# A change to a kernel

A Trainium2 kernel in raw Bass. Each change is traced through the code before it is run; then its result is given, and at the end why.

## The inputs

From the reference program:

~~~python
D_MODEL = 2048
BATCH = 1
SEQ = 512
DEPTH = 2
DEC_BATCH = 8
DEC_SEQ = 8
PAST_LEN = 2048
PAGE_SIZE = 128
D_A = D_MODEL // 2
HD_A = 64
N_Q_A = D_A // HD_A
N_KV_A = 4
GROUP_A = N_Q_A // N_KV_A
WINDOW = 128
D_B = D_MODEL // 2
DK_B = 128
DV_B = 128
H_B = D_B // DV_B
D_QKV_B = 2 * H_B * DK_B + H_B * DV_B
DN_CONV = 4
DN_CHUNK = 64
D_C = D_MODEL
CF_CONV = 31
N_EVEN = (DEPTH + 1) // 2
N_ODD = DEPTH // 2
D_IN_EVEN = N_Q_A * HD_A + 2 * N_KV_A * HD_A + D_A + D_QKV_B + 2 * H_B + D_B
D_IN_ODD = 3 * D_C
EPS = 1e-6
kernel_name = 'hybrid_swa_gdn_conformer_step'
_drawn_inputs = setup_inputs
def setup_inputs(seed: int = 0) -> dict:
    key = jax.random.key(seed)
    ks = jax.random.split(key, 24)
    f32 = jnp.float32
    def nrm(k, shape, scale):
        return jax.random.normal(k, shape, f32) * scale
    buf = min(WINDOW, PAST_LEN)
    dt = jnp.exp(jax.random.uniform(ks[12], (N_EVEN, H_B), f32, math.log(1e-3), math.log(1e-1)))
    return {
        'x_prompt': nrm(ks[0], (BATCH, SEQ, D_MODEL), 1.0),
        'x_sample': nrm(ks[1], (DEC_BATCH, DEC_SEQ, D_MODEL), 1.0),
        'cache_win_k': nrm(ks[2], (N_EVEN, DEC_BATCH, buf, N_KV_A, HD_A), 1.0),
        'cache_win_v': nrm(ks[3], (N_EVEN, DEC_BATCH, buf, N_KV_A, HD_A), 1.0),
        'state_dn': nrm(ks[4], (N_EVEN, DEC_BATCH, H_B, DK_B, DV_B), 0.1),
        'state_dn_conv': nrm(ks[5], (N_EVEN, DEC_BATCH, DN_CONV - 1, D_QKV_B), 1.0),
        'state_cf_conv': nrm(ks[6], (N_ODD, DEC_BATCH, CF_CONV - 1, D_C), 1.0),
        'norm_gain': 1.0 + nrm(ks[7], (DEPTH, D_MODEL), 0.02),
        'w_in_even': nrm(ks[8], (N_EVEN, D_MODEL, D_IN_EVEN), D_MODEL ** -0.5),
        'w_out_even': nrm(ks[9], (N_EVEN, D_A + D_B, D_MODEL), (D_A + D_B) ** -0.5),
        'attn_sinks': nrm(ks[10], (N_EVEN, N_Q_A), 0.5),
        'dn_conv_w': nrm(ks[11], (N_EVEN, DN_CONV, D_QKV_B), DN_CONV ** -0.5),
        'dn_a_log': jnp.log(jax.random.uniform(ks[13], (N_EVEN, H_B), f32, 1.0, 16.0)),
        'dn_dt_bias': dt + jnp.log(-jnp.expm1(-dt)),
        'dn_norm_gain': 1.0 + nrm(ks[14], (N_EVEN, DV_B), 0.02),
        'w_in_odd': nrm(ks[15], (N_ODD, D_MODEL, D_IN_ODD), D_MODEL ** -0.5),
        'w_out_odd': nrm(ks[16], (N_ODD, D_C, D_MODEL), D_C ** -0.5),
        'cf_conv_w': nrm(ks[17], (N_ODD, CF_CONV, D_C), CF_CONV ** -0.5),
        'cf_conv_b': nrm(ks[18], (N_ODD, D_C), 0.02),
        'cf_ln_gain': 1.0 + nrm(ks[19], (N_ODD, D_C), 0.02),
        'cf_ln_bias': nrm(ks[20], (N_ODD, D_C), 0.02),
        'final_norm_gain': 1.0 + nrm(ks[21], (D_MODEL,), 0.02),
    }
def setup_inputs(seed=0):
    import zlib
    import numpy as np
    out = dict(_drawn_inputs(seed))
    spreads = {}
    factors = {'attn_sinks': 32.622,
     'dn_norm_gain': 7.064,
     'cf_conv_b': 4.439,
     'cf_ln_gain': 31.198,
     'cf_ln_bias': 30.246,
     'final_norm_gain': 7.609}
    for name, (base, spread) in spreads.items():
        noise = np.random.default_rng([zlib.crc32(name.encode()), seed]).standard_normal(out[name].shape)
        drawn = base * np.exp(spread * noise) if base else spread * noise
        out[name] = jnp.asarray(drawn.astype(out[name].dtype))
    for name, factor in factors.items():
        out[name] = (out[name] * factor).astype(out[name].dtype)
    return out
~~~

## The kernel

This version passes the check below. Parts that the changes do not touch are left out, as marked.

~~~python
from contextlib import ExitStack
import numpy as np
import concourse.bass as bass
from concourse import mybir
F32 = mybir.dt.float32
F32R = mybir.dt.float32r
ALU = mybir.AluOpType
ACT = mybir.ActivationFunctionType
AX_X = mybir.AxisListType.X
P = 128
D = 2048
KT = D // P
NB, NT = 8, 8
SEQ = 512
NC = SEQ // P
NS = NB * NT
HP, HS = SEQ // 2, NS // 2
HALF = HP + HS
TOK = 2 * HALF
# ... lines 20 to 28 left out
N_HEAD, N_KV, N_Q, N_ZA = 1, 1 + 4 * H, 5 + 4 * H, 13 + 4 * H
N_OUT0 = N_ZA + 8
N_VG = N_OUT0 + KT
N_Z1 = N_VG + 2 * KT
N_OUT1 = N_Z1 + KT
# ... lines 34 to 57 left out
        self.sem, self.names, self.index = sem, names, {n: i for i, n in enumerate(names)}
# ... lines 59 to 62 left out
        self.sem, self.k = sem, 0
# ... lines 64 to 71 left out
IN_BLOCKS = range(FIRST, 5)
# ... lines 73 to 97 left out
SD = counts(["kg", "ssum", "vs", "dmask", "dmask2", "Mt", "Mtb", "attn", "mc", "solve", "Xt"]
# ... lines 99 to 101 left out
SP_ = counts(["gB", "nrm", "rn", "bn", "bp", "B"] + [f"vx{h}" for h in range(H)]
# ... lines 103 to 106 left out
SATT_ACT = {2: ["last"], 3: ["last_out"], 8: ["exp"], 12: ["turned"], 17: ["v_new0"], 23: ["v_new1"]}
# ... lines 108 to 124 left out
def by_slot(order, after):
    plan, last = {}, 0
    for n in order:
        last = max(last, _at[after[n]])
        plan.setdefault(last, []).append(n)
    return plan
# ... lines 131 to 137 stand in the diff
SATT_DVE = {5: "bias", 10: "prob", 14: "turned_new", 20: "out0", 26: "out1"}
POOL_PLAN = {0: ["scalars", "gB"], 3: ["nrm", "rn", "bn", "bp"], 4: ["B"], 7: ["L3"], 8: ["L4"]}
POOL_PLAN |= {PE_AT[f"a{l - 2}"] + 1: [f"L{l}"] for l in range(5, LEVELS)} | {30: ["f1", "f2", "f3", "f4", "f5"]}
# ... lines 141 to 144 left out
ZRING = 7
# ... lines 146 to 151 left out
SUMS_START, SUMS_VG, SUMS_MEAN, SUMS_LN, SUMS_END = 1, 3, 5, 6, 7
SCALED = (0, 0, 2 * KT)
SCALED_END = 4 * KT
# ... lines 155 to 161 stand in the diff
                y, win_k, win_v, dn_out, dnc_out, cf_out, cfs_out, swk_out, swv_out, sdn_out):
    x1_dram = nc.dram_tensor("x1_scratch", (KT, P, TOK), F32, kind="Internal").ap()
    with ExitStack() as ctx:
        def sb(name, shape, dt=F32):
            return ctx.enter_context(nc.sbuf_tensor(name, shape, dt))
        def sem(name):
            return ctx.enter_context(nc.semaphore(name))
        act_hi = sb("act_hi", [P, KT, TOK], F32R)
        act_lo = sb("act_lo", [P, KT, TOK], F32R)
        full = sb("full", [P, KT, TOK])
# ... lines 172 to 184 left out
        def halves(ap):
            return ap.rearrange("p (a c) -> p a c", a=2)
# ... lines 187 to 261 left out
        w_used = sem("w_used")
        acc_free = [sem("acc_free0"), sem("acc_free1")]
# ... lines 264 to 278 left out
        out_small, vnew_stored, dnc_stored = sem("out_small"), sem("vnew_stored"), sem("dnc_stored")
        prep, prep_pe, prep_act = sem("prep"), sem("prep_pe"), sem("prep_act")
        s0_in = [sem(f"s0_in{i}") for i in range(4)]
# ... lines 282 to 287 stand in the diff
        vtok_pe, vtok_done = sem("vtok_pe"), sem("vtok_done")
        scores, biased, exped, probs = sem("scores"), sem("biased"), sem("exped"), sem("probs")
        turned, turned_out, weighed, attn_out = sem("turned"), sem("turned_out"), sem("weighed"), sem("attn_out")
# ... lines 291 to 297 stand in the diff
        zz_tanh = sem("zz_tanh")
        centred, ln_sq, ln_aff, ln_tanh, y_done = (sem("centred"), sem("ln_sq"), sem("ln_aff"), sem("ln_tanh"),
                                                   sem("y_done"))
        ln_scaled = sem("ln_scaled")
        fin_stored = sem("fin_stored")
        n_small = 10
        finals = [(x1_stored, 16 * X1_STORES), (state_out, 16 * H), (dnc_stored, 16), (out_small, 16 * n_small),
                  (vnew_stored, 32), (cf_stored, 32 * KT), (fin_stored, 32 * KT)] \
# ... lines 306 to 314 left out
        zs_samp = arena[:, 10988:11500].rearrange("p (k a c) -> p k a c", k=8, a=2)
# ... lines 316 to 348 left out
        sqb = [arena[:, 0:TOK], arena[:, TOK:2 * TOK]]
        res = [arena[:, 2 * TOK:3 * TOK], arena[:, 3 * TOK:4 * TOK]]
        ssq, rstd = arena[:, 4 * TOK:5 * TOK], arena[:, 5 * TOK:6 * TOK]
        rstd_ps = mean_ps = gp[:, 0:2, 0:HALF]
# ... lines 353 to 368 left out
        zring = [arena[:, o + (2 + i) * TOK:o + (3 + i) * TOK] for i in range(ZRING)]
# ... lines 370 to 379 left out
        def _(sp):
            def weights(n, first=False):
                for half in range(2):
                    if not first:
                        sp.wait_ge(wlo_done, 2 * (n - N_HEAD) + half - 1)
                    sp.dma_start(w_raw[:, half, :], wt[n - N_HEAD, :, half * 1024:(half + 1) * 1024]) \
                        .then_inc(raw_in[half], 16)
            for a in range(2):
                for i in range(8):
                    if a == 0 and i == 1:
                        sp.dma_start(par[:], param).then_inc(par_in, 16)
                        sp.dma_start(wab, w_ab.rearrange("p (k c) -> p k c", c=32)).then_inc(wab_in, 16)
                    sp.dma_start(full[:, 2 * i:2 * i + 2, token_half(a)],
                                 x[2 * i:2 * i + 2, :, token_half(a)].rearrange("k p t -> p k t")).then_inc(x_in[a][i], 16)
                if a == 0:
                    sp.dma_start(ident, const[:, C_ID:C_ID + P]).then_inc(ident_in, 16)
                    weights(N_HEAD, first=True)
            sp.dma_start(cst[:, C_TRI:N_CONST], const[:, C_TRI:N_CONST]).then_inc(cst_in, 16)
            sp.dma_start(dnc[:, :, 1:9, :], dn_prev).then_inc(prev_in, 16)
            for n in range(N_HEAD + 1, N_Q):
                weights(n)
            def sampled_state(h):
                if h == 0:
                    sp.wait_ge(dve_h.sem, dve_h.at("y", H - 1))
                    sp.wait_ge(state_out, 16 * H)
                    sp.wait_ge(dnc_stored, 16)
                if h == 2:
                    sp.wait_ge(samp_dve, SD["Xt"])
                if h >= 4:
                    sp.wait_ge(sdn_stored[h % 4], 16)
                sp.dma_start(s0[h % 4], state_in[h].rearrange("p (b d) -> p b d", b=NB)).then_inc(s0_in[h % 4], 16)
# ... lines 411 to 414 left out
            for n in range(N_Q + 5, N_ZA + 1):
                weights(n)
            for s in sdn_stored:
                sp.wait_ge(s, 16 * (H // 4))
            sp.wait_ge(ys_done, 1)
            sp.dma_start(kc, k_cache.rearrange("r p b t -> p r b t")).then_inc(kc_in, 16)
            sp.dma_start(vc, v_cache.rearrange("p (b d) -> p b d", b=NB)).then_inc(vc_in, 16)
            for n in range(N_ZA + 1, N_OUT0):
                weights(n)
            def out_section(n0, source):
# ... lines 425 to 431 stand in the diff
                for j in range(2):
                    sp.dma_start(res[j], source[j]).then_inc(res_in[j], 16)
                for i in range(0, KT // 2 - 1):
                    for j in range(2):
                        weights(2 * i + (n0 + 2 + j))
                        sp.wait_ge(acc_free[1 - j], i + ((n0 + j) // 2 + 1))
                        sp.dma_start(res[j], source[2 * i + 2 + j]).then_inc(res_in[j], 16)
            out_section(N_OUT0, x)
            for i in range(0, KT // 2):
                for b in range(2):
                    weights(4 * i + (N_VG + 2 * b))
                    weights(4 * i + (N_VG + 2 * b + 1))
                    sp.wait_ge(u_free[b], i + 1)
                    sp.dma_start(u_s[b][:, :, 0:CP], cf_prev[2 * i + b]).then_inc(uprev_in[b], 16)
            for n in range(N_Z1, N_OUT1):
                weights(n)
            out_section(N_OUT1, x1_dram)
            for a, first, step in ((0, 0, 1), (1, 1, 2)):
                for k in range(first, KT, step):
                    sp.wait_ge(scaled, SCALED_END + KT * a + k + 1)
                    sp.dma_start(y[k][:, token_half(a)], full[:, k, token_half(a)]).then_inc(fin_stored, 16)
            for s, v in finals:
# ... lines 454 to 460 stand in the diff
                if e == 0 and not (isinstance(m, int) and m == 0):
                    pe.wait_ge(acc_free[s], m)
                for k in (2 * e, 2 * e + 1):
                    wk = slice(k * P, (k + 1) * P)
                    for j, (w, a) in enumerate(((w_hi, act_hi), (w_hi, act_lo), (w_lo, act_hi))):
                        for i in range(2):
                            ins = pe.matmul(acc[:, s, i, 0:HALF], w[:, s, wk], a[:, k, i * HALF:(i + 1) * HALF],
# ... lines 468 to 476 stand in the diff
                pe.wait_ge(acc_free[s], m)
                order = split_order(turn)
                for step in range(KT + LOW_LAG[turn]):
                    for low, pos in ((False, step), (True, step - LOW_LAG[turn])):
# ... lines 481 to 488 left out
                        for j, (w, a) in enumerate([(w_hi, act_lo)] if low else [(w_hi, act_hi), (w_lo, act_hi)]):
                            for i in range(2):
                                ins = pe.matmul(acc[:, s, i, 0:HALF], w[:, s, wk], a[:, k, i * HALF:(i + 1) * HALF],
                                                start=(not low and pos == 0 and j == 0), stop=(low and pos == KT - 1))
                ins.then_inc(w_used, 2)
            def sum_channels(source):
                for i in range(2):
                    ins = pe.matmul(gp[:, i, 0:HALF], ones, source[:, i * HALF:(i + 1) * HALF],
# ... lines 497 to 512 left out
            def half_sums(turn, a):
# ... lines 514 to 516 left out
                channel_sums(sqb[1], False, True, HALF_CHUNKS[a]).then_inc(norm_sum, 1)
            def half_tile(n, a, between=()):
                m, s = n // 2, n % 2
                for k in range(KT):
                    if a == 0 and k % 8 == 0:
                        pe.wait_ge(wlo_done, 2 * (n - N_HEAD) + k // 8 + 1)
                    if a == 0 and k == 0:
                        pe.wait_ge(acc_free[s], m)
# ... lines 525 to 528 left out
                    if a == 1 and k % 8 == 7:
                        ins.then_inc(w_used, 1)
# ... lines 531 to 535 left out
            def half_part(turn, n, a, low, between=()):
                m, s = n // 2, n % 2
                for k in range(KT):
                    wk = slice(k * P, (k + 1) * P)
                    if low:
# ... lines 541 to 543 left out
                        if a == 1 and k % 8 == 7:
                            ins.then_inc(w_used, 1)
                    else:
                        if a == 0 and k % 8 == 0:
                            pe.wait_ge(wlo_done, 2 * (n - N_HEAD) + k // 8 + 1)
                        if a == 0 and k == 0 and m:
                            pe.wait_ge(acc_free[s], m)
# ... lines 551 to 568 left out
            def start_sums(a):
# ... lines 570 to 574 left out
                channel_sums(ssq, True, True, HALF_CHUNKS[a], gp[:, a, HALF:]).then_inc(norm_sum, 1)
# ... lines 576 to 604 left out
            def head_step(it, kb, name):
# ... lines 606 to 638 left out
                elif name[0] == "x":
# ... lines 640 to 643 left out
                    if l < LEVELS - 1:
                        for c in range(NC):
                            for h_ in diagonal:
                                a_ = a1_d[:, c, :] if l in IN_BLOCKS else a1[:, c, h_]
# ... lines 648 to 699 left out
            def samp_step(name, h=None):
# ... lines 701 to 728 left out
                elif name in ST_PIECES:
                    g, piece = h, ST_PIECES.index(name)
                    i, first = piece // 2, piece % 2 * (NB // 2)
# ... lines 732 to 736 left out
                    dst = gp[:, 2, i * P:(i + 1) * P].rearrange("p (s t) -> p s t", s=2)
# ... lines 738 to 775 left out
            def att_scores(u):
                r, c, jj = u // 8, (u // 2) % 4, u % 2
                n = N_Q + 4 * r + 3
                pe.wait_ge(acc_free[n % 2], n // 2 + 1)
# ... lines 780 to 863 left out
                    att_weigh(u - 1)
            for t in range(16):
# ... lines 866 to 872 stand in the diff
                        for name, h in SAMP_PLAN[slot]:
                            samp_step(name, h)
# ... lines 875 to 878 left out
                    elif slot - SATT0 in SATT_PLAN:
# ... lines 880 to 882 left out
                        elif name == "last":
# ... lines 884 to 886 left out
            def out_section(n0, turn):
                first_tile(n0, turn)
                assert n0 % 2 == 1
                for n in range(n0 + 1, n0 + KT - 2):
                    tile_of(n // 2, n % 2)
                norm = NORM_VG if turn == 1 else NORM_END
                half_tile(n0 + KT - 2, 0)
                half_tile(n0 + KT - 1, 0)
                half_tile(n0 + KT - 2, 1, ((3, lambda: half_sums(turn, 0)),
                                           (9, lambda: spread_roots(norm, HALF_CHUNKS[0]))))
                half_tile(n0 + KT - 1, 1)
            out_section(N_OUT0, 1)
# ... lines 899 to 905 left out
            for i in range(0, KT - 1):
                tile_of(i + (N_VG + 2) // 2, (N_VG + 2) % 2)
                tile_of(i + (N_VG + 3) // 2, (N_VG + 3) % 2)
            def z_tiles(first, last):
                for n in range(N_Z1 + first, N_Z1 + last):
                    tile_of(n // 2, n % 2)
# ... lines 912 to 918 left out
            channel_sums(sqb[1], False, True).then_inc(norm_sum, 1)
            tile_of((N_Z1 + 6) // 2, (N_Z1 + 6) % 2)
            spread_roots(NORM_LN)
# ... lines 922 to 928 stand in the diff
        @block.scalar
        def _(act):
            def copy(out, in_, scale=1.0):
                return act.activation(out, in_, ACT.Copy, scale=scale)
            def split_hi(m, s, half):
                act.wait_ge(raw_in[half], 32 * m + 16 * s)
                if not (isinstance(m, int) and m == 0):
                    act.wait_ge(w_used, 4 * m + (2 * s - 3 + half))
# ... lines 937 to 940 left out
                    split_hi(m + s, 1 - s, e // 4)
            def tile_done(m, s):
# ... lines 943 to 950 stand in the diff
                    act.wait_ge(scaled, SCALED[turn] + KT * a + k + 1)
                    copy(act_hi[:, k, token_half(a)], full[:, k, token_half(a)]).then_inc(ahi_done, 1)
            def start_square(a, first, last):
                th = token_half(a)
                for k in range(first, last):
# ... lines 956 to 974 left out
            copy(halves(ab_t[:, SEQ:TOK]), gp[:, 2:4, HP:HALF]).then_inc(ab_copied, 1)
            def head_act(it, kb, name):
# ... lines 977 to 985 left out
                elif name[0] == "A":
                    l = int(name[1])
                    act.wait_ge(pe_h.sem, pe_h.at(f"a{l}", it))
                    a_ = gp[:, 1, 0:NC * HP2].rearrange("p (c t) -> p c t", t=HP2)
# ... lines 990 to 1005 left out
            def evacuate_qkv(hp, j):
# ... lines 1007 to 1012 left out
                copy(cin_s[:, :, 3:3 + NT].rearrange("p (a b) t -> p a b t", a=2),
                     acc[:, s, :, HP:HALF].rearrange("p a (b t) -> p a b t", t=NT)).then_inc(acc_free[s], 1)
# ... lines 1015 to 1017 left out
            def z_gate(hp):
                tile_done(2 * hp + 2, 0)
                act.wait_ge(conv_silu, 3 * hp + 3)
                act.activation(halves(conv_t), acc_of(0), ACT.Tanh, scale=0.5).then_inc(z_tanh, 1)
# ... lines 1022 to 1036 left out
            def evacuate_kv(j):
                tile_done((N_KV + j) // 2, (N_KV + j) % 2)
                if j == 0:
                    act.wait_ge(conv_silu, 3 * H)
                    act.wait_ge(acc_free[0], 2 * H + 1)
                    act.wait_ge(last_taken, 3 * H)
                    act.wait_ge(pe_h.sem, pe_h.at("o_chan", H - 2))
                copy(halves(kv[:, j, :]), acc_of((N_KV + j) % 2)).then_inc(acc_free[(N_KV + j) % 2], 1)
# ... lines 1045 to 1069 left out
            def query(j):
# ... lines 1071 to 1076 left out
                copy(full[:, j, :].rearrange("p (a c) -> p a c", a=2), acc_of((N_Q + j) % 2)) \
                    .then_inc(acc_free[(N_Q + j) % 2], 1)
# ... lines 1079 to 1130 left out
            for t in range(16):
                n = N_Q + t
                for e in range(8):
# ... lines 1134 to 1137 left out
                    if slot == 1:
                        act.wait_ge(w_used, 2 * N_Q)
                        copy(halves(kv[:, 3, :]), acc_of(0)).then_inc(acc_free[0], 1)
# ... lines 1141 to 1144 left out
                    if e == 4 and t > 8:
                        tile_done((n - 1) // 2, (n - 1) % 2)
                        if t > 9:
                            act.wait_ge(acc_free[n % 2], (n - 2) // 2 + 1)
                        act.activation(halves(za_t), acc_of((n - 1) % 2), ACT.Tanh, scale=0.5).then_inc(z_tanh, 1)
# ... lines 1150 to 1157 left out
                    else:
                        for name in SATT_ACT.get(slot - SATT0, ()):
                            if name == "last":
# ... lines 1161 to 1172 left out
                            elif name[0:5] == "v_new":
                                act.wait_ge(sa_pe, SAP[name])
                                if name == "v_new0":
                                    act.wait_ge(out_small, 16 * n_small)
                                if name == "v_new1":
                                    act.wait_ge(sa_pe, SAP["weigh0"])
                                    act.wait_ge(vnew_stored, 16)
# ... lines 1180 to 1185 stand in the diff
            def out_section(n0, turn):
                def post(j, jp, first=False):
                    if isinstance(j, int):
                        act.wait_ge(acc_free[(n0 + j) % 2], (n0 + j) // 2 + 1)
                    if not first:
                        act.wait_ge(sq_summed, SUM_BASE[turn] + j - 1)
# ... lines 1192 to 1202 stand in the diff
                    n = n0 + j
                    split_hi((n + 1) // 2, (n + 1) % 2, 0)
                    split_hi((n + 1) // 2, (n + 1) % 2, 1)
                    post(j - 1, (j - 1) % 2, first=True)
                for i in range(0, KT // 2 - 2):
                    for b in range(2):
                        n = n0 + 3 + b
                        for half in range(2):
                            split_hi(i + (n + 1) // 2, (n + 1) % 2, half)
                        act.wait_ge(acc_free[1 - b], i + ((n0 + 2 + b) // 2 + 1))
                        post(2 * i + 2 + b, b)
                post_half(n0, turn, KT - 2, 0)
                post_half(n0, turn, KT - 1, 0)
            def post_half(n0, turn, j, a):
# ... lines 1217 to 1219 left out
                else:
                    act.wait_ge(acc_free[(n0 + j) % 2], (n0 + j) // 2 + 1)
                th = token_half(a)
                act.activation(sqb[j % 2][:, th], full[:, j, th], ACT.Square).then_inc(sq_done, 1)
                if turn == 1:
                    act.dma_start(x1_dram[j][:, th], full[:, j, th]).then_inc(x1_stored, 16)
# ... lines 1226 to 1237 left out
            def gate(m, s, j, b, first=False):
                act.wait_ge(w_used, 4 * m + (2 * s + 2))
                if not first:
                    act.wait_ge(acc_free[0], j + N_VG // 2)
                act.activation(halves(tg[b]), acc_of(s), ACT.Sigmoid).then_inc(acc_free[1], 1)
            def taps(j, b, part):
                act.wait_ge(acc_free[0], j + (N_VG // 2 + 2))
# ... lines 1245 to 1272 left out
            def z_tanh_(j):
                act.wait_ge(w_used, 2 * (N_Z1 + j + 1))
                if j >= ZRING:
                    act.wait_ge(y_done, j - ZRING + 1)
                act.activation(halves(zring[j % ZRING]), acc_of((N_Z1 + j) % 2), ACT.Tanh, scale=0.5) \
                    .then_inc(zz_tanh, 1)
            def affine(k):
                act.wait_ge(ln_scaled, k + 1)
                act.activation(full[:, k, :], full[:, k, :], ACT.Identity, scale=lg[:, k:k + 1],
                               bias=lb[:, k:k + 1]).then_inc(ln_aff, 1)
                act.wait_ge(ln_aff, k + 1)
                if k >= 2:
                    act.wait_ge(y_done, k - 1)
                act.activation(sqb[k % 2], full[:, k, :], ACT.Tanh).then_inc(ln_tanh, 1)
            for t in range(KT + 1):
                n = N_Z1 + t
# ... lines 1289 to 1291 left out
                if t == 0:
# ... lines 1293 to 1295 left out
                    z_tanh_(0)
                    taps(KT - 1, 1, 1)
                if 1 < t < KT:
                    z_tanh_(t - 1)
                for k in LN_SQ.get(t, ()):
                    act.wait_ge(centred, k + 1)
# ... lines 1302 to 1314 stand in the diff
            for k in range(0, KT, 2):
                act.wait_ge(scaled, SCALED_END + KT + k + 1)
                act.dma_start(y[k][:, token_half(1)], full[:, k, token_half(1)]).then_inc(fin_stored, 16)
            act.wait_ge(fin_stored, 32 * KT)
        @block.vector
        def _(dve):
# ... lines 1321 to 1324 left out
            def tt(out, a, b, op):
                return dve.tensor_tensor(out, a, b, op)
            def stt(out, a, scalar, b, op0, op1):
                return dve.scalar_tensor_tensor(out=out, in0=a, scalar=scalar, in1=b, op0=op0, op1=op1)
# ... lines 1329 to 1332 left out
            ADD, SUB, MUL = ALU.add, ALU.subtract, ALU.mult
# ... lines 1334 to 1340 left out
            def act_lo_even(turn, k):
                dve.wait_ge(ahi_done, HI_BASE[turn] + split_order(turn).index(k) + 1)
                tt(act_lo[:, k, :], full[:, k, :], act_hi[:, k, :].bitcast(F32), SUB).then_inc(alo_even, 1)
            def token_norm(norm, sums):
                dve.wait_ge(norm_sum, sums)
                ts(ms6, gp[:, 3, 0:6], 1.0 / D, EPS, MUL, ADD).then_inc(var_ready, 1)
                dve.wait_ge(root, norm + 1)
                dve.tensor_copy(r6_wide, per_row(r6, P)).then_inc(root_wide, 1)
            def half_variance(norm, sums, a):
                dve.wait_ge(norm_sum, sums)
                bank, lo = (a, HALF + 3 * a) if norm - a == NORM_START else (3, 3 * a)
                ts(ms6[:, 3 * a:3 * a + 3], gp[:, bank, lo:lo + 3], 1.0 / D, EPS, MUL, ADD).then_inc(var_ready, 1)
# ... lines 1353 to 1355 left out
            def half_scale(gain, a, k):
                dst = full[:, k, token_half(a)]
                stt(dst, dst, par[:, gain + k:gain + k + 1], rstd_ps[:, a, :], MUL, MUL).then_inc(scaled, 1)
# ... lines 1359 to 1362 left out
            def start_sum(a, first, last):
                th = token_half(a)
                for k in range(first, last):
# ... lines 1366 to 1368 left out
                    else:
                        dve.wait_ge(sq_used, KT * a + k)
                        tt(ssq[:, th], ssq[:, th], sqb4[k % 4][:, th], ADD).then_inc(sq_used, 1)
# ... lines 1372 to 1403 left out
            tt(halves(ab_t[:, SEQ:TOK]), halves(ab_t[:, SEQ:TOK]), rstd_ps[:, :, HP:HALF], MUL).then_inc(ab_out, 1)
            chan = lambda k: gates[:, :, k, :].rearrange("p h c -> p c h")
            def gate_inputs():
# ... lines 1407 to 1415 left out
                stt(xm, xa, -1.0, xa, MUL, ALU.min).then_inc(prep, 1)
# ... lines 1417 to 1440 left out
            def conv_tap(hp, kb, j, tap):
                if tap == 0:
                    m, s = 2 * hp + (1 + j) // 2, (1 + j) % 2
                    dve.wait_ge(acc_free[s], m + 1)
# ... lines 1445 to 1449 left out
                a_, b_ = cin_p[:, tap:tap + SEQ], cin_s[:, :, tap:tap + NT]
# ... lines 1451 to 1467 left out
            def z_product(hp):
                dve.wait_ge(z_tanh, hp + 1)
                stt(halves(full[:, 8 + hp, :]), halves(conv_t), 1.0, acc_of(0), ADD, MUL).then_inc(acc_free[0], 1)
# ... lines 1471 to 1488 left out
            def head_dve(it, kb, name):
# ... lines 1490 to 1576 left out
                else:
                    pe_at("o_chan")
                    dve.wait_ge(acc_free[0], 2 * it + 3)
                    dst = halves(full[:, 8 + it, :])[:, :, 0:HP]
# ... lines 1581 to 1607 left out
            def samp_dve_step(name):
                pe_at = lambda n: dve.wait_ge(samp_pe, SPE[n])
                own = lambda n: dve.wait_ge(samp_dve, SD[n])
# ... lines 1611 to 1681 left out
            def samp_out():
                dve.wait_ge(samp_pe, SPE["o_chan"])
                for a_ in range(2):
                    dst = full[:, 8:16, a_ * HALF + HP:(a_ + 1) * HALF]
# ... lines 1686 to 1715 left out
            def za_product(i):
# ... lines 1717 to 1721 left out
                dst = halves(full[:, i, :])[:, :, 0:HP]
                stt(dst, halves(za_t)[:, :, 0:HP], 0.5, dst, MUL, MUL)
                dve.tensor_copy(zs_samp[:, i], halves(za_t)[:, :, HP:HALF]).then_inc(acc_free[n % 2], 1)
            def samp_att(name):
                if name == "bias":
                    dve.wait_ge(sa_pe, SAP["scores"])
                    for i_, nb in enumerate((3, 3, 2)):
                        stt(prob_s[:, 3 * i_:3 * i_ + nb, :],
                            gp[:, i_, 0:136 * nb].rearrange("p (b t) -> p b t", b=nb), 0.125,
                            per_group(cst[:, C_WIN:C_WIN + W + NT], nb), MUL, ADD).then_inc(sa_dve, 1)
                    own("bias2")
                    dve.tensor_reduce(amax_s, prob_s, AX_X, ALU.max).then_inc(sa_dve, 1)
                    own("max")
                    sink = par[:, P_SINKS:P_SINKS + 1]
                    ts(amax_s, amax_s, sink, None, ALU.max).then_inc(sa_dve, 1)
                    own("max2")
                    ts(nmax_s, amax_s, -1.0).then_inc(sa_dve, 1)
                    own("neg")
                    ts(dsink_s, nmax_s, sink, None, ADD).then_inc(sa_dve, 1)
                elif name == "prob":
                    dve.wait_ge(sa_act, SAA["exp"])
                    tt(esum_s, esum_s, dsink_s, ADD).then_inc(sa_dve, 1)
                    own("den")
                    dve.reciprocal(esum_s, esum_s).then_inc(sa_dve, 1)
                    own("inv")
# ... lines 1747 to 1750 left out
                else:
                    r = int(name[3])
                    dve.wait_ge(sa_pe, SAP[f"weigh{r}"])
                    for a_ in range(2):
# ... lines 1755 to 1760 stand in the diff
                for e in range(8):
                    slot = 8 * t + e
                    for name in SAMP_DVE.get(slot, ()):
# ... lines 1764 to 1770 left out
                        if phase == 2:
                            att_probs(u)
                    elif slot - SATT0 in SATT_DVE:
# ... lines 1774 to 1796 stand in the diff
                dve.wait_ge(ahi_done, HI_BASE[turn] + KT)
                dve.wait_ge(alo_odd, LO_BASE[turn] + KT // 2)
                for j in (1, 2):
                    n = n0 + j
# ... lines 1801 to 1803 left out
                for i in range(0, KT // 2 - 2):
                    for b in range(2):
                        n = n0 + 3 + b
# ... lines 1807 to 1809 left out
                add_half(n0, turn, KT - 2, 0)
                add_half(n0, turn, KT - 1, 0)
            def add_half(n0, turn, j, a):
                n, th = n0 + j, token_half(a)
# ... lines 1814 to 1816 left out
                else:
                    dve.wait_ge(w_used, 2 * n + 2)
                tt(full[:, j, th], acc[:, n % 2, a, 0:HALF], res[j % 2][:, th], ADD) \
                    .then_inc(half_added if a == 0 else acc_free[n % 2], 1)
# ... lines 1821 to 1823 left out
            dve.wait_ge(x1_stored, 16 * KT)
# ... lines 1825 to 1843 left out
            dve.wait_ge(x1_stored, 16 * X1_STORES)
# ... lines 1845 to 1855 left out
            def glu(j, b, rnd):
                dve.wait_ge(w_used, 4 * j + (4 * (N_VG // 2 + 1) + 2))
                dve.wait_ge(acc_free[1], j + (N_VG // 2 + 1))
                dve.wait_ge(u_free[b], rnd + 1)
                tt(halves(u_p[b][:, CP:CP + SEQ]), acc[:, 0, :, 0:HP], halves(tg[b])[:, :, 0:HP], MUL)
                tt(u_s[b][:, :, CP:CP + NT].rearrange("p (a b) t -> p a b t", a=2),
                   acc[:, 0, :, HP:HALF].rearrange("p a (b t) -> p a b t", t=NT),
                   halves(tg[b])[:, :, HP:HALF].rearrange("p a (b t) -> p a b t", t=NT), MUL).then_inc(acc_free[0], 1)
            def conv_taps(j, b, rnd, taps):
                for k in taps:
                    wk = cfw[:, j, k:k + 1]
                    c_ = (c_s, c_o)[k % 2]
                    if k == 0:
                        dve.wait_ge(acc_free[0], j + (N_VG // 2 + 2))
# ... lines 1870 to 1913 left out
            for half in range(2):
                split_lo((N_Z1 + 1) // 2, (N_Z1 + 1) % 2, half)
            def z_gate(t):
                dve.wait_ge(zz_tanh, t)
                zr = zring[(t - 1) % ZRING]
                s = (N_Z1 + t - 1) % 2
                stt(halves(zr), halves(zr), 1.0, acc_of(s), ADD, MUL).then_inc(acc_free[s], 1)
            conv_taps(KT - 1, 1, KT // 2 - 1, range(0, 22))
            for half in range(2):
                split_lo((N_Z1 + 2) // 2, (N_Z1 + 2) % 2, half)
            conv_taps(KT - 1, 1, KT // 2 - 1, range(22, CF))
            z_gate(1)
            combine(KT - 1, 1)
# ... lines 1927 to 1934 stand in the diff
                    split_lo((n + 1) // 2, (n + 1) % 2, 0)
                    split_lo((n + 1) // 2, (n + 1) % 2, 1)
                if t == 3:
# ... lines 1938 to 1941 left out
                    for k in range(KT):
                        tt(halves(full[:, k, :]), halves(full[:, k, :]), mean_ps, SUB).then_inc(centred, 1)
                if t == 6:
                    token_norm(NORM_LN, SUMS_LN)
                if t == 7:
# ... lines 1947 to 1954 stand in the diff
                    fence()
                    dve.wait_ge(acc_free[(N_Z1 + k) % 2], (N_Z1 + k) // 2 + 1)
                    stt(full[:, k, :], full[:, k, :], 0.5, zring[k % ZRING], MUL, MUL).then_inc(y_done, 1)
            out_section(N_OUT1, 3)
            for a in range(2):
# ... lines 1960 to 1962 left out
                for k in range(KT):
                    half_scale(P_GF, a, k)
                    if a == 0 and k == 5:
                        add_half(N_OUT1, 3, KT - 2, 1)
                if a == 0:
                    add_half(N_OUT1, 3, KT - 1, 1)
        @block.gpsimd
        def _(pool):
# ... lines 1971 to 1974 left out
            def tt(out, a, b, op=ALU.mult):
                return pool.tensor_tensor(out, a, b, op)
# ... lines 1977 to 1985 left out
            pool.memset(mhalf[:, 0:8], -0.5).then_inc(acc_free[0], 1)
            pool.memset(mhalf[:, 8:16], -0.5).then_inc(w_used, 2)
# ... lines 1988 to 1996 left out
            def sum_half(turn, a):
# ... lines 1998 to 2000 left out
                tt(ssq[:, th], ssq[:, th], sqb[0][:, th], ALU.add).then_inc(sq_summed, 1)
# ... lines 2002 to 2026 left out
            def take_last(hp, j):
                m, s = 2 * hp + (1 + j) // 2, (1 + j) % 2
                pool.wait_ge(acc_free[s], m + 1)
# ... lines 2030 to 2032 left out
            def head_pool(it, name):
                own = lambda n: pool.wait_ge(pool_h.sem, pool_h.at(n, it))
# ... lines 2035 to 2102 left out
            def samp_pool_step(name):
                own = lambda n: pool.wait_ge(samp_pool, SP_[n])
# ... lines 2105 to 2155 left out
            pool.dma_start(win_v, v_tok[:, NC - 1].rearrange("p r d -> p (r d)")).then_inc(out_small, 16)
            pool.wait_ge(kc_in, 16)
            for r in range(2):
                pool.dma_start(win_k[r], kv[:, 2 * r, blk(NC - 1):blk(NC - 1) + P]).then_inc(out_small, 16)
                pool.dma_start(swk_out[r, :, :, 0:W - NT], kc[:, r, :, NT:W]).then_inc(out_small, 16)
                for a_ in range(2):
                    pool.dma_start(swk_out[r, :, 4 * a_:4 * a_ + 4, W - NT:W],
                                   kv[:, 2 * r, a_ * HALF + HP:(a_ + 1) * HALF].rearrange("p (b t) -> p b t", t=NT)) \
                        .then_inc(out_small, 16)
            pool.wait_ge(vc_in, 16)
            pool.dma_start(swv_out[0:W - NT], vc[NT:W].rearrange("p b d -> p (b d)")).then_inc(out_small, 16)
# ... lines 2167 to 2295 left out
    def tiles(w, first=0):
# ... lines 2297 to 2356 left out
~~~

## The check

Each version is built for the chip and then run in the instruction-level simulator with its race detector on. The run must end, and the outputs must be finite and agree with the reference within bounds. A version can fail by a data race, a semaphore race, a deadlock, NaN or inf, wrong values, a read of memory that it has not written, or a refusal by the build. The simulator fills memory that was never written with NaN and refuses most reads of bytes that still belong to an earlier tile.

## Change 1, to the kernel above

~~~diff
--- before.py
+++ after.py
@@ -131,7 +131,7 @@
 SAMP_DVE, SAMP_ACT = by_slot(SD, _after), by_slot(SA, _aact)
 LN_SQ = {3: range(0, 6), 4: range(6, 12), 5: range(12, 16)}
 LN_Y = {7: (0, 1), 8: (2, 3), 9: (4, 5), 10: (6, 7), 11: (8, 9)} | {k + 2: (k,) for k in range(10, 13)}
-LN_Y |= {15: (13, 14), 16: (15,)}
+LN_Y |= {15: (13, 14)}
 SAD = counts(["bias0", "bias1", "bias2", "max", "max2", "neg", "sub", "den", "inv", "prob", "turned_new",
               "out0", "out1"])
 SAA = counts(["exp", "turned", "v_new0", "v_new1"])
@@ -155,7 +155,7 @@
 EARLY = 3
 X1_STORES = KT + 2
 def split_order(turn):
-    return [(k + 8) % KT for k in range(KT)] if turn == 1 else list(range(KT))
+    return [*range(6), *range(8, KT), 6, 7] if turn == 1 else list(range(KT))
 def blk(c):
     return (c // 2) * HALF + (c % 2) * P
 def hybrid_step(nc, x, wt, w_ab, const, param, dn_prev, state_in, k_cache, v_cache, cf_prev,
@@ -282,6 +282,7 @@
         sdn_stored = [sem(f"sdn_stored{i}") for i in range(4)]
         ys_done = sem("ys_done")
         gated, halved = sem("gated"), sem("halved")
+        act_used, half_y = sem("act_used"), sem("last_y_without_gate")
         samp_pe, samp_dve = sem("samp_pe"), sem("samp_dve")
         samp_act, samp_pool = sem("samp_act"), sem("samp_pool")
         kc_in, vc_in = sem("kc_in"), sem("vc_in")
@@ -291,7 +292,7 @@
         q_samp_put = sem("q_samp_put")
         sa_pe, sa_dve, sa_act = sem("sa_pe"), sem("sa_dve"), sem("sa_act")
         res_in = [sem("res_in0"), sem("res_in1")]
-        res_free, x1_stored = sem("res_free"), sem("x1_stored")
+        x1_stored = sem("x1_stored")
         u_free, uprev_in = [sem("u_free0"), sem("u_free1")], [sem("uprev_in0"), sem("uprev_in1")]
         cf_stored = sem("cf_stored")
         tap_prod, tap_sum, c_done, c_summed = sem("tap_prod"), sem("tap_sum"), sem("c_done"), sem("c_summed")
@@ -425,7 +426,9 @@
                 weights(n0)
                 weights(n0 + 1)
                 if n0 == N_OUT0:
-                    sp.wait_ge(res_free, 1)
+                    sp.wait_ge(gated, 1)
+                    sp.wait_ge(out_small, 16 * n_small)
+                    sp.wait_ge(vnew_stored, 32)
                 else:
                     sp.wait_ge(acc_free[0], N_VG // 2 + 1 + KT)
                     sp.wait_ge(x1_stored, 16 * X1_STORES)
@@ -454,7 +457,7 @@
                 sp.wait_ge(s, v)
         @block.tensor
         def _(pe):
-            def proj(m, s, e):
+            def proj(m, s, e, frees_act=False):
                 half = e // 4
                 if e % 4 == 0:
                     pe.wait_ge(wlo_done, 4 * m + (2 * s + half - 1))
@@ -468,9 +471,11 @@
                                             start=(k == 0 and j == 0), stop=(k == KT - 1 and j == 2))
                 if e % 4 == 3:
                     ins.then_inc(w_used, 1)
-            def tile_of(m, s):
+                elif frees_act:
+                    ins.then_inc(act_used, 1)
+            def tile_of(m, s, frees_act=False):
                 for e in range(8):
-                    proj(m, s, e)
+                    proj(m, s, e, frees_act)
             def first_tile(n, turn):
                 m, s = n // 2, n % 2
                 pe.wait_ge(wlo_done, 4 * m + 2 * s)
@@ -866,7 +871,7 @@
                 n = N_Q + t
                 for e in range(8):
                     slot = 8 * t + e
-                    proj(n // 2, n % 2, e)
+                    proj(n // 2, n % 2, e, frees_act=(t == 15))
                     if slot == 0:
                         head_step(H - 1, 1, "o_chan")
                     if slot < ATT0 - 1:
@@ -922,7 +927,7 @@
             for i in range((N_Z1 + 7) // 2, N_OUT1 // 2):
                 tile_of(i, 0)
                 tile_of(i, 1)
-            tile_of(N_OUT1 // 2, 0)
+            tile_of(N_OUT1 // 2, 0, frees_act=True)
             out_section(N_OUT1, 3)
             half_sums(3, 1)
             spread_roots(NORM_END + 1, HALF_CHUNKS[1])
@@ -943,8 +948,15 @@
                 act.wait_ge(w_used, 4 * m + (2 * s + 2))
             def act_split(turn, first=0, last=KT):
                 for k in split_order(turn)[first:last]:
+                    e, half = k // 2, k // 8
                     if turn == 3:
                         act.wait_ge(y_done, k + 1)
+                    else:
+                        act.wait_ge(gated, 2 if k == 7 else 1)
+                    if e % 4 == 3:
+                        act.wait_ge(w_used, 2 * (N_OUT0 if turn == 1 else N_OUT1) - 1 + half)
+                    else:
+                        act.wait_ge(act_used, 6 * (turn // 2) + e + 1 - half)
                     copy(act_hi[:, k, :], full[:, k, :]).then_inc(ahi_done, 1)
             def half_split(turn, a, first, last):
                 for k in range(first, last):
@@ -1180,6 +1192,7 @@
                                 copy(v_new[0:NT], gp[0:NT, 0:2, :].rearrange("p k (b d) -> p (k b) d", d=P)) \
                                     .then_inc(sa_act, 1)
             n = N_OUT0 - 1
+            act_split(1, 0, 12)
             tile_done(n // 2, n % 2)
             act.wait_ge(acc_free[1 - n % 2], (n - 1) // 2 + 1)
             act.activation(halves(za_t), acc_of(n % 2), ACT.Tanh, scale=0.5).then_inc(z_tanh, 1)
@@ -1192,11 +1205,7 @@
                     act.activation(sqb[jp], full[:, j, :], ACT.Square).then_inc(sq_done, 1)
                     if turn == 1:
                         act.dma_start(x1_dram[j], full[:, j, :]).then_inc(x1_stored, 16)
-                if turn == 1:
-                    act.wait_ge(w_used, 2 * n0)
-                    act_split(turn, 0, 8)
-                    act.wait_ge(gated, 1)
-                act_split(turn, 8)
+                act_split(turn, 12 if turn == 1 else KT - 1)
                 split_hi((n0 + 1) // 2, (n0 + 1) % 2, 0)
                 split_hi((n0 + 1) // 2, (n0 + 1) % 2, 1)
                 for j in (1, 2):
@@ -1302,13 +1311,15 @@
                     if k >= 2:
                         act.wait_ge(c_summed, KT + k - 1)
                     act.activation(sqb[k % 2], full[:, k, :], ACT.Square).then_inc(ln_sq, 1)
-                if t == KT:
-                    act.wait_ge(w_used, 2 * N_OUT1)
+                if t == KT - 1:
                     act_split(3, 0, 6)
-                    z_tanh_(t - 1)
-                    act_split(3, 6, 8)
                 for k in LN_Y.get(t, ()):
                     affine(k)
+                if t == KT - 1:
+                    affine(KT - 1)
+            act_split(3, 6, 12)
+            z_tanh_(KT - 1)
+            act_split(3, 12, KT - 1)
             out_section(N_OUT1, 3)
             post_half(N_OUT1, 3, KT - 2, 1)
             post_half(N_OUT1, 3, KT - 1, 1)
@@ -1755,6 +1766,11 @@
                         ins = dve.tensor_copy(full[:, 4 * r:4 * r + 4, a_ * HALF + HP:(a_ + 1) * HALF],
                                               gp[:, 2, 0:256].rearrange("p (j a c) -> p j a c", j=4, a=2)[:, :, a_, :])
                     ins.then_inc(sa_dve, 1)
+            def gate_samples(first, last):
+                for a_ in range(2):
+                    dst = full[:, first:last, a_ * HALF + HP:(a_ + 1) * HALF]
+                    ins = stt(dst, zs_samp[:, first:last, a_, :], 0.5, dst, MUL, MUL)
+                return ins
             own = lambda n_: dve.wait_ge(sa_dve, SAD[n_])
             for t in range(16):
                 n = N_Q + t
@@ -1774,23 +1790,23 @@
                         samp_att(SATT_DVE[slot - SATT0])
                     if e == 4 and t > 8:
                         za_product(t - 9)
+                        if t == 15:
+                            own("out1")
+                            for n_ in (N_ZA + 5, N_ZA + 6):
+                                dve.wait_ge(acc_free[n_ % 2], n_ // 2 + 1)
+                            gate_samples(0, 7).then_inc(gated, 1)
                     next_split(n // 2, n % 2, e)
-            act_lo_even(1, 8)
+            for k in split_order(1)[0:11:2]:
+                act_lo_even(1, k)
             za_product(7)
-            own("out1")
-            for n in (N_OUT0 - 2, N_OUT0 - 1):
-                dve.wait_ge(acc_free[n % 2], n // 2 + 1)
-            dve.wait_ge(out_small, 16 * n_small)
-            dve.wait_ge(vnew_stored, 32)
-            for a_ in range(2):
-                dst = full[:, 0:8, a_ * HALF + HP:(a_ + 1) * HALF]
-                stt(dst, zs_samp[:, :, a_, :], 0.5, dst, MUL, MUL).then_inc((res_free, gated)[a_], 1)
+            dve.wait_ge(acc_free[(N_ZA + 7) % 2], (N_ZA + 7) // 2 + 1)
+            gate_samples(7, 8).then_inc(gated, 1)
             def out_section(n0, turn):
                 def add_residual(m, s, j, jp, rnd):
                     dve.wait_ge(w_used, 4 * m + (2 * s + 2))
                     dve.wait_ge(res_in[jp], 16 * rnd + (16 if turn == 1 else 16 + 8 * KT))
                     tt(halves(full[:, j, :]), acc_of(s), halves(res[jp]), ADD).then_inc(acc_free[s], 1)
-                for k in split_order(turn)[2 if turn == 1 else 8::2]:
+                for k in split_order(turn)[12 if turn == 1 else 10::2]:
                     act_lo_even(turn, k)
                 for half in range(2):
                     split_lo((n0 + 1) // 2, (n0 + 1) % 2, half)
@@ -1927,8 +1943,12 @@
             for t in range(1, KT + 1):
                 n = N_Z1 + t
                 if t == KT:
-                    for k in (0, 2, 4):
-                        act_lo_even(3, k)
+                    act_lo_even(3, 2)
+                    act_lo_even(3, 4)
+                    dve.wait_ge(ln_tanh, KT)
+                    stt(full[:, KT - 1, :], sqb[(KT - 1) % 2], 1.0, full[:, KT - 1, :], ADD, MUL).then_inc(half_y, 1)
+                    act_lo_even(3, 6)
+                    act_lo_even(3, 8)
                 if t > 1:
                     z_gate(t)
                 if 1 < t < KT:
@@ -1947,8 +1967,14 @@
                     dve.wait_ge(root_out, NORM_LN + 1)
                 for k in LN_Y.get(t, ()):
                     tt(halves(full[:, k, :]), halves(full[:, k, :]), rstd_ps, MUL).then_inc(ln_scaled, 1)
+                if t == KT - 1:
+                    tt(halves(full[:, KT - 1, :]), halves(full[:, KT - 1, :]), rstd_ps, MUL).then_inc(ln_scaled, 1)
+                    act_lo_even(3, 0)
                 if t == KT:
-                    act_lo_even(3, 6)
+                    k = KT - 1
+                    dve.wait_ge(half_y, 1)
+                    dve.wait_ge(acc_free[(N_Z1 + k) % 2], (N_Z1 + k) // 2 + 1)
+                    stt(full[:, k, :], full[:, k, :], 0.5, zring[k % ZRING], MUL, MUL).then_inc(y_done, 1)
                 for k in LN_Y.get(t, ()):
                     dve.wait_ge(ln_tanh, k + 1)
                     order(stt(full[:, k, :], sqb[k % 2], 1.0, full[:, k, :], ADD, MUL))
~~~

### Trace

1. The hunks in order.
- `LN_Y` loses 16:(15,).
- `split_order(1)` becomes 0–5, 8–15, 6, 7.
- New semaphores are `act_used` and `half_y`; `res_free` goes. `gated` now has two increments at different times.
- SP's first residual load waits on `gated`, `out_small` and `vnew_stored`.
- `proj`/`tile_of` gain `frees_act`, used for the tile at t=15 and for `tile_of(N_OUT1 // 2, 0)`.
- `act_split` waits per k. On ACT, 12 copies move ahead of the last `za_t` Tanh, and turn 3's copies move around z tile 15.
- DVE gates samples in two parts (channels 0–6, then 7). It re-places its `act_lo_even` calls and unrolls k=15 of the layer norm.

2. Tile numbers. `D_B`=1024 and `DV_B`=128 give H=8. Then N_KV=33, N_Q=37, N_ZA=45, N_OUT0=53, N_VG=69, N_Z1=101, N_OUT1=117. The t=15 tile is n=52 (s=0), and `tile_of(58, 0)` is n=116, the last z tile. Both are the last readers of `act_hi`/`act_lo` before the rewrite, so the flag sits on the right tiles.

3. Does `act_used` count correctly? `elif frees_act` fires for e=0,1,2,4,5,6, six per tile. The wait is `6 * (turn // 2) + e + 1 - half`: turn 1 gives e=0→1, e=2→3, e=4→4, e=6→6, and turn 3 gives 7 to 12. For e=3 and e=7 the wait uses `w_used`. The pool starts it at 2 and each tile adds 2, so tile 52 reaches 105 and 106, and `2 * N_OUT0 - 1 + half` is 105 and 106. For tile 116 the values are 233 and 234, and `2 * N_OUT1 - 1 + half` matches. The increment rides the last matmul of step e, after `(w_hi, act_lo)`; the Trainium skill's TensorE page states that matmuls start and complete in program order. Therefore neither `act_hi` of k=2e, 2e+1 nor `act_lo` of k=2e is overwritten early: DVE's `act_lo` write waits on `ahi_done`, which follows the same wait.

4. Does the new `split_order(1)` keep parity? Positions 0–5 hold 0–5, positions 6–13 hold 8–15, and positions 14 and 15 hold 6 and 7. Even positions hold even k. DVE does `[0:11:2]` = 0,2,4,8,10,12, then `[12::2]` = 14,6: eight values, each once, in position order. ACT does positions 0–11, then 12–15 through `act_split(turn, 12 ...)`. Pool's odd half is left out and is not judged here.

5. Who protects `full` for turn 1? Channels 0–6 need the prompt product and the sample gate. At t=15, e=4, DVE runs `za_product(6)`, then waits `own("out1")`, then `acc_free` for n=50 (sem 0 ≥ 26) and n=51 (sem 1 ≥ 26), then `gate_samples(0, 7).then_inc(gated, 1)`. `za_product(i)` increments after its `zs_samp` copy, so 26 on each semaphore covers i=0..6. Channel 7 waits `gated` 2, reached after `za_product(7)` and `acc_free[0]` ≥ 52//2+1 = 27. The operands have shape [P, 7, 32] on both sides, then [P, 1, 32]. Only the second instruction of each pair carries the increment; the skill calls the VectorE queue strict FIFO, and the two write disjoint columns.

6. Could `own("out1")` at slot 124 precede its producer on DVE? The producer runs at slot SATT0+26, in the branch above the e==4 block. SATT0's line is left out; the old loop already requires SATT0+26 ≤ 127. Only SATT0 of 99 to 101 would make DVE wait on itself, and no printed line shows that.

7. Is there a cycle on turn 1? ACT's `act_split(1, 0, 12)` needs `gated` 1, which needs `z_tanh` for tile 51, issued by ACT at t=15, e=4, earlier. It also needs `act_used` up to 6, from PE's tile 52, whose accumulator (tile 50) is already freed. DVE's six low parts need `ahi_done` up to index 11, within ACT's 12. Then ACT writes `za_t` for tile 52, DVE runs `za_product(7)` and raises `gated` to 2, and ACT finishes 14, 15, 6, 7. No instruction waits forward.

8. The removed DVE waits on `out_small` and `vnew_stored`. SP now makes both before `res` is loaded. ACT's first Square into `sqb` waits `acc_free` of tile 53, which needs `res_in`, hence those two. The old `res_free` also followed `za_product(7)`; `gated` 1 does not. If `za_t` lay in arena columns 1152–2304, the load of `res` would race with it. Its placement is left out; `zs_samp` at 10988 is clear. This stays an open exposure without a line showing overlap.

9. Turn 3, t=15. ACT does `z_tanh_(14)`, then `act_split(3, 0, 6)`, needing `y_done` ≤ 6 and `act_used` 7 to 9. Tile 116 needs `acc_free[0]` 58, given by `z_gate(14)`. DVE does `z_gate(15)`, scales 13 and 14, then 15 (`ln_scaled` = 16), then `act_lo_even(3, 0)`. That needs only ACT's first copy, issued before any `affine`. ACT then runs `affine(13)`, `affine(14)` and `affine(15)`; their `y_done` waits are 12, 13 and 14. The 14th comes from DVE's k=13, which needs `ln_tanh` 14, already past. The order resolves.

10. Turn 3, t=16. DVE takes low 2 and 4, waits `ln_tanh` 16, and forms `full[15]` with `half_y`. Low 6 and 8 need ACT's `act_split(3, 6, 12)`: `w_used` 233 for k=6, `act_used` 10 for k=8, `y_done` up to 12. ACT's next `z_tanh_(15)` needs `w_used` 234 and `y_done` 9. `z_gate(16)` then raises `acc_free[0]` to 59; DVE waits `half_y` 1 and 116//2+1 = 59, and writes `y_done` 16. ACT's k=12..14 need at most 15, finished at t=15; k=15 follows in `out_section`. DVE's remaining `[10::2]` is 10, 12, 14.

11. Is k=15 still correct numerically and in memory? Scale, affine, tanh, (tanh+1)·x and 0.5·z keep their old order. `sqb[1]` is reused from k=13 only after `y_done` 14, and ACT's next Square follows tile 117's residual add, which DVE issues after the `half_y` read. `ln_scaled`, `ln_tanh` and `y_done` each still reach 16 in index order.

12. Weighing. The counts, the orders and the queue cycles close on printed lines. The riskiest new access is the early overwrite of `act_hi` while tiles 52 and 116 still run; `ins.then_inc(act_used, 1)` with the matching wait closes it. The hidden `za_t` placement and SATT0 remain the doubts, with a race in `res` as the likelier failure of the two. The forecast is a pass.

Verdict before the run: it passes the check (chance of passing: 77 in 100).

### Result

The version passed the check. It also gave the right result on a Trainium2 chip.

## Why change 1 passed

A near version deadlocked:

~~~text
DeadlockException: Deadlock detected!
simulate(): machine quiescent with 50 timeline(s) still parked — deadlock:
  core 0 I-17445: parked on SemWait { wait: SyncWait { sync_type: semaphore, id: 176, ant_name: Some("gated"), wait_mode: sem_ge_imm, wait_value: Some(2), wait_reg: None }, receive_overhead_ns: 4 }
  core 0 I-21238: parked on SemWait { wait: SyncWait { sync_type: semaphore, id: 132, ant_name: Some("ahi_done"), wait_mode: sem_ge_imm, wait_value: Some(39), wait_reg: None }, receive_overhead_ns: 7 }
[cut]
~~~

From that version to this one:

~~~diff
--- before.py
+++ after.py
@@ -953,5 +953,5 @@
                         act.wait_ge(y_done, k + 1)
                     else:
-                        act.wait_ge(gated, 1 if k < 7 else 2)
+                        act.wait_ge(gated, 2 if k == 7 else 1)
                     if e % 4 == 3:
                         act.wait_ge(w_used, 2 * (N_OUT0 if turn == 1 else N_OUT1) - 1 + half)
~~~

The easiest place to break is the early `act_split(1, 0, 12)`, which ACT now issues before the last `za_t` Tanh. By `split_order(1)` it covers channels 0–5 and 8–13. The second `gated` increment comes from `gate_samples(7, 8).then_inc(gated, 1)`, behind `za_product(7)`, which consumes that Tanh's `za_t`. So no copy among the first twelve may ask for 2. `act.wait_ge(gated, 2 if k == 7 else 1)` keeps it so: only channel 7 needs the second gating, and it sits last, at position 15. The first increment covers channels 0–6; channels 8–15 are not written by `gate_samples`.

The near version's `1 if k < 7 else 2` asked for 2 already at k=8, position 6. The message shows I-17445 parked on `gated` 2: likely ACT at k=8. It shows I-21238 parked on `ahi_done` 39: likely DVE's `act_lo_even(1, 8)`, since 39 is 32+6+1 if the base, a left-out line, is 32. That call stands before `za_product(7)`, so ACT and DVE wait on each other whatever the timing. The rule, from the code and the message: a wait must not need an increment that depends on a later instruction of the same queue.

The trace in hindsight. The forecast was right. Step 7 decided it: all twelve early copies need only `gated` 1, and ACT then writes `za_t` before anything asks for 2. It did not single out channels 8–13, where the near version hung, and step 12 named the `act_hi` overwrite as the riskiest access instead.

Step 7 is false in "up to index 11": the last early low part is k=12, at index 10, so its wait asks for a count of 11 above the base. ACT's twelve copies still cover it.

Steps 6 and 8 rested on left-out lines (`SATT0`, the place of `za_t`). The pass settles step 6's self-wait, and shows no race on `res` in the simulator's run.

To carry over. When part of a loop of copies is moved ahead of an instruction that a later semaphore increment depends on, check each moved index, in the reordered sequence, against the value its wait asks for.
